# A change to a kernel

A Trainium2 kernel in raw Bass. Each change is traced through the code before it is run; then its result is given, and at the end why.

## The inputs

From the reference program:

~~~python
D_MODEL = 2048
BATCH = 1
SEQ = 256
DEPTH = 1
DN_HEADS = 16
DN_DK = 128
DN_DV = 128
DN_CONV = 4
DN_CHUNK = 64
DN_QK = DN_HEADS * DN_DK
DN_V = DN_HEADS * DN_DV
DA_HEADS = 16
DA_HEAD_DIM = 64
DA_V_DIM = 2 * DA_HEAD_DIM
DA_QK = DA_HEADS * 2 * DA_HEAD_DIM
DA_V = DA_HEADS * DA_V_DIM
Q_BLOCK = 128
D_FF = -(-8 * D_MODEL // (3 * 256)) * 256
DEEPNORM_ALPHA = (2 * DEPTH) ** 0.25
DEEPNORM_BETA = (8 * DEPTH) ** -0.25
LN_EPS = 1e-5
RMS_EPS = 1e-6
IN_SIZES = (DN_QK, DN_QK, DN_V, DN_V, DN_HEADS, DN_HEADS, DA_QK, DA_QK, DA_V, D_MODEL, D_MODEL)
D_IN = sum(IN_SIZES)
kernel_name = 'hybrid_gdn_diffattn_alibi_deepnorm'
_drawn_inputs = setup_inputs
def setup_inputs(seed: int = 0) -> dict:
    key = jax.random.key(seed)
    ks = jax.random.split(key, 16)
    f32 = jnp.float32
    bounds = _partition_bounds()
    def dense(k, shape, fan_in, gain=1.0):
        return jax.random.normal(k, shape, f32) * (gain * fan_in ** -0.5)
    col_scale = np.ones((D_IN,), np.float32)
    col_scale[bounds[2]:bounds[3]] = DEEPNORM_BETA
    col_scale[bounds[8]:bounds[9]] = DEEPNORM_BETA
    x = jax.random.normal(ks[0], (BATCH, SEQ, D_MODEL), f32)
    w_in = dense(ks[1], (DEPTH, D_MODEL, D_IN), D_MODEL) * jnp.asarray(col_scale)
    conv_w = dense(ks[2], (DEPTH, DN_CONV, 2 * DN_QK + DN_V), DN_CONV)
    a_log = jnp.log(jax.random.uniform(ks[3], (DEPTH, DN_HEADS), f32, 1.0, 16.0))
    dt = jnp.exp(jax.random.uniform(ks[4], (DEPTH, DN_HEADS), f32, math.log(1e-3), math.log(1e-1)))
    dt_bias = dt + jnp.log(-jnp.expm1(-dt))
    dn_norm_w = 1.0 + 0.02 * jax.random.normal(ks[5], (DEPTH, DN_DV), f32)
    da_lambda = 0.1 * jax.random.normal(ks[6], (DEPTH, 4, DA_HEAD_DIM), f32)
    da_norm_w = 1.0 + 0.02 * jax.random.normal(ks[7], (DEPTH, DA_V_DIM), f32)
    w_branch_a = dense(ks[8], (DEPTH, DN_V, D_MODEL), DN_V, DEEPNORM_BETA)
    w_branch_b = dense(ks[9], (DEPTH, DA_V, D_MODEL), DA_V, DEEPNORM_BETA)
    w_out = dense(ks[10], (DEPTH, D_MODEL, D_MODEL), D_MODEL, DEEPNORM_BETA)
    ln_g = 1.0 + 0.02 * jax.random.normal(ks[11], (DEPTH, 2, D_MODEL), f32)
    ln_b = 0.02 * jax.random.normal(ks[12], (DEPTH, 2, D_MODEL), f32)
    w_gate = dense(ks[13], (DEPTH, D_MODEL, D_FF), D_MODEL, DEEPNORM_BETA)
    w_up = dense(ks[14], (DEPTH, D_MODEL, D_FF), D_MODEL, DEEPNORM_BETA)
    w_down = dense(ks[15], (DEPTH, D_FF, D_MODEL), D_FF, DEEPNORM_BETA)
    return {'x': x, 'w_in': w_in, 'conv_w': conv_w, 'a_log': a_log, 'dt_bias': dt_bias,
            'dn_norm_w': dn_norm_w, 'da_lambda': da_lambda, 'da_norm_w': da_norm_w,
            'w_branch_a': w_branch_a, 'w_branch_b': w_branch_b, 'w_out': w_out,
            'ln_g': ln_g, 'ln_b': ln_b, 'w_gate': w_gate, 'w_up': w_up, 'w_down': w_down}
def setup_inputs(seed=0):
    import zlib
    import numpy as np
    out = dict(_drawn_inputs(seed))
    spreads = {}
    factors = {'a_log': 3.048, 'dn_norm_w': 8.0, 'da_lambda': 3.354, 'da_norm_w': 8.0}
    for name, (base, spread) in spreads.items():
        noise = np.random.default_rng([zlib.crc32(name.encode()), seed]).standard_normal(out[name].shape)
        drawn = base * np.exp(spread * noise) if base else spread * noise
        out[name] = __import__('jax').numpy.asarray(drawn.astype(out[name].dtype))
    for name, factor in factors.items():
        out[name] = (out[name] * factor).astype(out[name].dtype)
    return out
~~~

## The kernel

This version passes the check below. Parts that the changes do not touch are left out, as marked.

~~~python
import math
from contextlib import ExitStack
import numpy as np
import concourse.bass as bass
from concourse import mybir
F32 = mybir.dt.float32
I32 = mybir.dt.int32
F32R = mybir.dt.float32r
ALU = mybir.AluOpType
ACT = mybir.ActivationFunctionType
X = mybir.AxisListType.X
P = 128
D = 2048
SEQ = 256
TOK = SEQ // P
KC = D // P
HEADS = 16
HB = 4
NB = HEADS // HB
CH = 64
SB = 32
CONV = 4
D_FF = -(-8 * D // (3 * 256)) * 256
NG = 512
TK = 2
CONV_SLOTS = [(8, 10), (16, 18), (24, 26)]
DA_TURN = [{19: 5, 20: 2, 21: 5, 22: 4}, {25: 3, 26: 4, 28: 4, 29: 3, 30: 2}]
DA_TURN_FIRST = [{s: 2 for s in range(8, 16)}, {s: 2 for s in range(16, 24)}]
HEAD_SLOTS = [0, 6, 12, 18]
PV_SLOTS = [5, 11, 17, 23]
OH_SLOTS = [9, 15, 21, 27]
OT2_SLOTS = [11, 17, 23, 29]
CONV_LINKS, BUILD_LINKS, SCAN_LINKS, DA_LINKS = 12, 14, 7, 25
OT_SLOTS = (12, 14)
TURN = range(1, 7)
TURN_HI = 8
GAIN = (11, 13)
XP = [(0, 2), (2, 4), (4, 8), (8, 12), (12, 16)]
HALVED = 2
ROWS = range(2, 6)
WARM = 2
LATE_LO = 4
ROUNDS = 5
TPG = KC // TK
RING = 4
AHEAD = 3
ALPHA = 2.0 ** 0.25
LAMBDA_INIT = 0.8 - 0.6 * math.exp(0.0)
LN_EPS = 1e-5
RMS_EPS = 1e-6
FG = D_FF // NG
PIECES = [(0, 4), (4, 8), (8, FG)]
BODY = 4 * TPG
N_DN, N_DA = 0, NB * BODY
N_GB = N_DA + NB * BODY
N_BR = N_GB + BODY
N_OUT = N_BR + 2 * BODY
N_FFN = N_OUT + BODY
N_TILES = N_FFN + 2 * TPG * FG + 4 * (D_FF // P // TK)
LEVELS = 6
CONST = {}
# ... lines 62 to 66 left out
NCONST = _at
PARAM = {}
# ... lines 69 to 72 left out
NPARAM = _at
SC = {"beta": (0, 8), "eg": (8, 16), "tail": (16, 24), "g": (24, 32), "glo": (32, 40)}
NSC = 40
NCUR = 24
DS = {"e": (0, 8), "rinv": (8, 16), "rk": (16, 24), "ss": (24, 32), "qs": (32, 40), "os": (40, 48), "rs": (48, 56)}
NDS = 56
def build(nc, xT, xrow, weights, w_ab, consts, early, params, lam_in, ln_in, out):
    ctx = ExitStack()
    def sb(name, shape, dt=F32):
        return ctx.enter_context(nc.sbuf_tensor(name, shape, dt))
    def sem(name):
        return ctx.enter_context(nc.semaphore(name))
    with ctx:
# ... lines 86 to 88 left out
        def tmp(name, shape):
            return dn.enter_context(nc.sbuf_tensor(name, shape, F32))
        cT = tmp("cT", [P, 3, HB, SEQ])
        decm = tmp("decm", [P, 8, P])
        AT = tmp("AT", [P, 8, P])
        QKT = tmp("QKT", [P, 8, P])
        TTf = tmp("TTf", [P, 8, P])
        T = tmp("T", [P, 8, CH])
# ... lines 97 to 105 left out
        S = tmp("S", [P, HB, P])
        zs = tmp("zs", [P, 2, NG])
        g_hi, g_lo = (dn.enter_context(nc.sbuf_tensor(n, [P, 8, P], F32R)) for n in ("g_hi", "g_lo"))
        g_r = dn.enter_context(nc.sbuf_tensor("g_r", [P, TOK * HEADS], F32R))
# ... lines 110 to 123 left out
        sm = sb("sm", [P, 72])
        after_r = sb("after_r", [P, P], F32R)
        dsm = sb("dsm", [P, NDS])
        half = sb("half", [P, 8])
# ... lines 128 to 131 left out
        lnmv = sb("lnmv", [P, TOK, 2])
# ... lines 133 to 144 left out
        pg = [[ctx.enter_context(nc.psum_tensor(f"pg{a}{t}", [P, NG], F32)) for t in range(TOK)] for a in range(2)]
        B = [ctx.enter_context(nc.psum_tensor(f"B{i}", [P, NG], F32)) for i in range(4)]
        def c(name):
            a, b = CONST[name]
            return cst[:, a:b]
        def s_(name):
            a, b = SC[name]
            return cur[:, a:b]
# ... lines 153 to 155 left out
        C8 = [b[:, 0:8 * SB].rearrange("p (h d) -> p h d", h=8) for b in B]
        def conv_bank(kind, half):
            return B[1 if kind == 0 and half else 0]
        def bc(ap, n):
            return ap.unsqueeze(2).broadcast_to([P, ap.shape[1], n])
        def rep(ap, m):
            return ap.unsqueeze(1).broadcast_to([P, m, ap.shape[1]])
        def d_(name):
            a, b = DS[name]
            return dsm[:, a:b]
        def by_body(ap):
            return ap.rearrange("p (j h) -> p j h", h=HB)
        def flat(ap):
            return ap.rearrange("p a b -> p (a b)")
        def units(buf):
            return buf[:, :, :, :].rearrange("p t h d -> p (t h) d")
# ... lines 172 to 176 left out
        def xt(a, b):
            return xt4[a // 4][:, a % 4:a % 4 + b - a, :]
# ... lines 179 to 181 left out
        def ring(r):
            return whi[:, r], wlo[:, r]
        def stay(i):
            return [flat(act_b[:, f, 4 * i:4 * i + 4, :]).rearrange("p (k n) -> p k n", k=TK) for f in range(2)]
        def out_at(q):
            return stay(q) if q < RING else ring(q - RING)
        def ffn_at(f):
            return ring(f % RING) if f < RING or f >= TPG else stay(f - RING)
        LAST = 2 * (FG - 8)
        def end_at(s):
            return stay(s - 3 * LAST) if 3 * LAST <= s < 3 * LAST + 2 else ring(s % RING)
# ... lines 193 to 198 left out
        half_full = [sem(f"half_full{i}") for i in range(HALVED)]
        ab_full = sem("ab_full")
        first_hi = sem("first_hi")
        first_lo = sem("first_lo")
        zeros = sem("zeros")
        const_full = sem("const_full")
        ln_full = sem("ln_full")
        lnT_full = sem("lnT_full")
        xres_full = [sem("xres_full0"), sem("xres_full1")]
        xres_used = sem("xres_used")
        out_full = sem("out_full")
        x_hi = sem("x_hi")
        x_lo = sem("x_lo")
        once = """pe_passed pe_ab pe_abT act_ab2 dve_ab2 act_abT dve_two pe_sc0 act_pro dve_pro dve_sc0 act_tot dve_lam act_lam
            dve_lnT dve_x1 pe_x1T act_x1f act_x1T dve_x1T pe_y act_beta act_var dve_var act_root act_sig act_xn pro_chain ln_chain""".split()
        counted = """pe_conv dve_conv act_silu dve_cw act_tap
            dve_g rows pe_dt act_decay pe_ktok act_sqk dve_ktail pe_kk dve_at dve_t act_tt pe_p dve_p pe_t
            pe_p21 act_p21 pe_x21 act_x21 pe_v dve_v pe_kq dve_qk
            pe_z dve_vn pe_so act_s act_o0 pe_ks dve_r pe_o1 dve_o1 pe_qtok act_osq act_sqq
            dve_oh pe_oT act_oT dve_oT
            dve_qkT pe_s dve_s1 dve_mx act_exp dve_pd pe_pT act_pT pe_pv act_oss dve_oh2 pe_oT2
            act_oT2 dve_oT2 dve_m pe_mT dve_turn act_mT dve_mT dve_qs pool_rs dve_ss pool_rinv dve_os pool_os pool_chain conv_chain build_chain scan_chain da_chain gain_chain""".split()
        N = {n: sem(n) for n in once + counted}
        class Chain:
            def __init__(self, eng, sm_, base=0):
                self.eng, self.sem, self.base, self.n = eng, sm_, base, 0
            def mark(self, ins):
                self.n += 1
                ins.then_inc(self.sem, 1)
                return self.base + self.n
            def until(self, count):
                self.eng.wait_ge(self.sem, count)
            def __call__(self, ins):
                self.until(self.mark(ins))
        def hi(buf, k, n, t0=0, t1=SEQ):
            return buf[:, 0, bass.ds(k, n), t0:t1]
        def lo(buf, k, n, t0=0, t1=SEQ):
            return buf[:, 1, bass.ds(k, n), t0:t1]
        def ffn_walk(eng, up, down):
            n, g, cnt = N_FFN, 4 * NB + 2 + NB + 2, NB
            up(n, g, cnt, None)
            with eng.Fori(1, 4) as f:
                up(n + 2 * TPG * f, g + f, cnt + f, (act_x, 4 * (f - 1)), f - 1)
# ... lines 242 to 258 left out
        def _(sp):
            def x_in(i):
                a, b = XP[i]
                sp.dma_start(xt(a, b), xT[a // 4, :, a % 4:a % 4 + b - a, :]).then_inc(xt_full[i], 16)
            def w_in(i):
                if i < HALVED:
                    sp.dma_start(raw[:, i, 0], weights[i][:, 0:NG]).then_inc(half_full[i], 16)
                    sp.dma_start(raw[:, i, 1], weights[i][:, NG:2 * NG]).then_inc(raw_full[i], 16)
                else:
                    sp.dma_start(raw[:, i].rearrange("p k n -> p (k n)"), weights[i]).then_inc(raw_full[i], 16)
            for i in range(4):
                x_in(i)
                w_in(i)
            x_in(4)
            sp.dma_start(w_first, w_ab.rearrange("p (k c) -> p k c", c=2 * HEADS)).then_inc(ab_full, 16)
            total = weights.shape[0]
            def later(m, rs=range(RING)):
                for r in rs:
                    sp.wait_ge(hi_done, RING * m + r - RING + 1)
                    sp.wait_ge(lo_done, RING * m + r - RING + 1)
                    sp.dma_start(raw[:, r].rearrange("p k n -> p (k n)"),
                                 weights[bass.ds(RING * m + r, 1)].rearrange("o p n -> (o p) n")
                                 ).then_inc(raw_full[r], 16)
            out_m = N_OUT // RING
            later(1, range(0, 2))
            sp.dma_start(cst[:, :], consts).then_inc(const_full, 16)
            sp.dma_start(par[:, :], params).then_inc(const_full, 16)
            sp.dma_start(vda[:, 0, 0:4 * CH], lam_in).then_inc(const_full, 16)
            later(1, range(2, RING))
            with sp.Fori(2, out_m) as m:
                later(m)
            sp.wait_ge(N["dve_oT2"], 1 + HEADS)
            sp.dma_start(ln_rows, ln_in[0, 0, :, :].rearrange("a (c p) -> (a c) p", p=P)).then_inc(lnT_full, 16)
            for g in range(2):
                sp.dma_start(xres[g], xrow[g]).then_inc(xres_full[g], 16)
            for i in range(6):
                later(out_m + i)
                if i == 1:
                    sp.wait_ge(N["dve_m"], 1 + NB)
                if 1 <= i < 5:
                    a = slice((i - 1) * NG, i * NG)
                    sp.dma_start(lnp[:, :, a], ln_in[0, :, :, a]).then_inc(ln_full, 16)
                if i in (3, 5):
                    g = (i + 1) // 2
                    sp.wait_ge(xres_used, g - 1)
                    sp.dma_start(xres[g % 2], xrow[g]).then_inc(xres_full[g % 2], 16)
            at = out_m + 6
            with sp.Fori(at, total // RING) as m:
                later(m)
            sp.wait_ge(N["dve_x1"], 8)
            sp.dma_start(lnp, ln_in[1]).then_inc(ln_full, 16)
            for i in range(8):
                t, cq = divmod(i, 4)
                sp.wait_ge(N["dve_x1"], 8 + i + 1)
                sp.dma_start(out[0, t * P:(t + 1) * P, cq * NG:(cq + 1) * NG], y[:, t, cq * NG:(cq + 1) * NG]
                             ).then_inc(out_full, 16)
            sp.wait_ge(out_full, 16 * 8)
        @block.tensor
        def _(pe):
            def mm(o, l, r, start=True, stop=True):
                return nc.tensor.matmul(o, l, r, start=start, stop=stop)
# ... lines 320 to 350 left out
            def half_tile(m, at, x, k0, pair, t, first, last):
                pe.wait_ge(hi_done, m + 1)
                pe.wait_ge(lo_done, m + 1)
                for k in range(TK):
                    xh = x[:, 0, k0 + k, t * P:(t + 1) * P]
                    xl = x[:, 1, k0 + k, t * P:(t + 1) * P]
                    mm(pg[pair][t][:, :], xh, at[0][:, k, :], first and k == 0, False)
                    mm(pg[pair][t][:, :], xh, at[1][:, k, :], False, False)
                    end = mm(pg[pair][t][:, :], xl, at[0][:, k, :], False, last and k == TK - 1)
                return end
# ... lines 361 to 387 left out
            def x_ready(s):
                need = {4: 4, 6: 5}
                if s in need:
                    pe.wait_ge(x_hi, need[s])
                    pe.wait_ge(x_lo, need[s])
            def turn_conv(j, kind, half):
                pe.wait_ge(evac[[0, 1, 0][kind]], 2 * j + [1, 1, 2][kind])
                pe.wait_ge(N["dve_conv"], 1 + 6 * j + 2 * kind + (0 if kind == 0 else half))
                if kind == half == 0 and not isinstance(j, int):
                    pe.wait_ge(N["act_sqq"], 1 + j)
# ... lines 398 to 407 left out
            def dn_conv(j, s):
                for kind, slots in enumerate(CONV_SLOTS):
                    for half in range(2):
                        if s == (slots[0] if kind == 0 else slots[half]):
                            turn_conv(j, kind, half)
            def waits_end():
                pe.sem_inc(N["pe_passed"], 1)
            def sub(q):
                return slice(q * SB, (q + 1) * SB)
# ... lines 417 to 543 left out
            def da_mix(j, s):
# ... lines 545 to 553 left out
                for h, s0 in enumerate(HEAD_SLOTS):
# ... lines 555 to 564 left out
                    if s == s0 + 4:
                        pe.wait_ge(N["dve_pd"], 1 + HB * j + h + 1)
                        pe.wait_ge(N["dve_oT2"], 1 + HB * j + max(h - 1, 0))
                        pe.wait_ge(N["dve_oT"], 1 + 2 * NB)
                        for i in range(3):
                            last = nc.tensor.transpose(B[0][:, i * P:(i + 1) * P], pr[:, 0, i * P:(i + 1) * P], ident)
                        last.then_inc(N["pe_pT"], 1)
                for h in range(HB):
                    if s == OT2_SLOTS[h]:
                        pe.wait_ge(N["dve_oh2"], 1 + HB * j + h + 1)
                        pe.wait_ge(N["dve_oT2"], 1 + HB * j + h)
                        pe.wait_ge(N["act_pT"], 1 + HB * j + min(h + 2, HB))
                        pe.wait_ge(N["dve_oT"], 1 + 2 * NB)
# ... lines 578 to 580 left out
            def turn_rows(cnt, n):
                pe.wait_ge(N["dve_m"], 1 + cnt + 1)
                pe.wait_ge(N["dve_mT"], 1 + cnt)
                for t in range(TOK):
                    for i in range(4):
                        last = nc.tensor.transpose(B4[t][:, i, :], hraw[:, t, i * P:(i + 1) * P], ident)
                last.then_inc(N["pe_mT"], 1)
            def body(n, g, a, mixes=(), before=None):
                for i in range(4):
                    pair = i % 2
                    pe.wait_ge(evac[pair], g + i // 2)
                    for q in range(TPG):
                        s = i * TPG + q
                        if before:
                            before(s)
                        gemm_tile(n + s, s, a, TK * q, pair, q == TPG - 1)
                        for mix in mixes:
                            mix(s)
# ... lines 599 to 622 left out
            def pair_of_groups(n, g, regs, x1=False):
                if x1:
                    first_up(n, g)
                for i in range(1 if x1 else 0, 2):
                    pe.wait_ge(evac[i], g)
                    for q in range(TPG):
                        gemm_tile(n + i * TPG + q, q, regs[i], TK * q, i, q == TPG - 1)
            pe.wait_ge(N["dve_oT2"], 1 + HEADS)
            g0 = 4 * NB + 2
            pair_of_groups(N_BR, g0, (act_a, act_b))
            with pe.Fori(1, NB) as j:
                pair_of_groups(N_BR + 2 * TPG * j, g0 + j, (act_a, act_b))
            def merged_ready(s):
                if s in (0, TPG - 2):
                    pe.wait_ge(N["dve_mT"], 1 + NB - (s == 0))
            def turn_x1(t, cq):
                i = 4 * t + cq
                pe.wait_ge(N["act_xn"], i + 1)
                if i >= 4:
                    pe.wait_ge(N["act_x1f"], i - 3)
                for q in range(4):
                    last = nc.tensor.transpose(B4[i % 4][:, q, :],
                                               y[:, t, (4 * cq + q) * P:(4 * cq + q + 1) * P], ident)
                last.then_inc(N["pe_x1T"], 1)
# ... lines 647 to 665 left out
            def up(n, g, cnt, place, cq=None):
                pair_of_groups(n, g, (act_a, act_a), isinstance(n, int) and n == N_FFN)
            def down(piece, n, g, tiles, buf, cnt, place):
                pe.wait_ge(N["dve_mT"], 1 + cnt - 1)
                for i in range(4):
                    pe.wait_ge(evac[i % 2], g + i // 2)
# ... lines 672 to 681 left out
                    for q in range(tiles):
                        if piece == 2 and i == 0 and q == tiles - 2:
                            pe.wait_ge(N["dve_mT"], 1 + cnt)
                        gemm_tile(n + tiles * i + q, tiles * i + q, buf, TK * q, i % 2, q == tiles - 1)
                        if piece == 2 and i == 0 and q == 1:
# ... lines 687 to 689 left out
        def _(act):
            def copy(o, i, scale=1.0):
                return nc.scalar.activation(o, i, ACT.Copy, scale=scale)
            def split(n, s):
                if isinstance(n, int) and n + s + AHEAD >= N_TILES:
                    return
                rounds, r = divmod(s + AHEAD, RING)
                act.wait_ge(raw_full[r], (16 // RING) * n + 16 * (rounds + 1))
                act.wait_ge(tile_used, n + s)
                copy(whi[:, r], raw[:, r]).then_inc(hi_done, 1)
            def split_to(m, used, at):
                act.wait_ge(raw_full[m % RING], 16 * (m // RING + 1))
                act.wait_ge(tile_used, used)
                copy(at[0], raw[:, m % RING]).then_inc(hi_done, 1)
            def x_in(i):
                a, b = XP[i]
                act.wait_ge(xt_full[i], 16)
                copy(act_x[:, 0, a:b, :], xt(a, b)).then_inc(x_hi, 1)
            def w_in(i):
                if i < HALVED:
                    act.wait_ge(half_full[i], 16)
                    copy(whi[:, i, 0], raw[:, i, 0]).then_inc(first_hi, 1)
                    act.wait_ge(raw_full[i], 16)
                    copy(whi[:, i, 1], raw[:, i, 1]).then_inc(hi_done, 1)
                else:
                    act.wait_ge(raw_full[i], 16)
                    copy(whi[:, i], raw[:, i]).then_inc(hi_done, 1)
# ... lines 717 to 751 left out
            def rows_out(pair, dst, func=ACT.Copy, scale=1.0):
                for t in range(TOK):
                    last = nc.scalar.activation(dst(t), pg[pair][t][:, :], func, scale=scale)
                last.then_inc(evac[pair], 1)
            def dn_evac(n, i, j):
                act.wait_ge(tile_used, n)
                if i < 3:
                    act.wait_ge(N["pe_conv"], 1 + 6 * j + 2 * i)
                    rows_out(i % 2, lambda t: hraw[:, t, :])
                else:
                    act.wait_ge(N["dve_oh"], 1 + 2 * j)
                    rows_out(1, lambda t: zs[:, t, :], ACT.Silu)
            def dn_conv(j, s):
                for kind, slots in enumerate(CONV_SLOTS):
                    if s in slots:
                        half = slots.index(s)
                        act.wait_ge(N["pe_conv"], 1 + 6 * j + 2 * kind + half + 1)
                        if half == 0:
                            act.wait_ge(N[("pe_ks", "pe_v", "pe_qtok")[kind]], 1 + (1, 2, 1)[kind] * j)
# ... lines 771 to 839 left out
            def body(n, evac_fn, mixes=()):
                for s in range(BODY):
                    split(n, s)
                    for mix in mixes:
                        mix(s)
                    if s % TPG == TPG - 1:
                        evac_fn(n + s + 1, s // TPG)
# ... lines 847 to 866 left out
            def da_mix(j, s):
# ... lines 868 to 876 left out
                for h, s0 in enumerate(HEAD_SLOTS):
# ... lines 878 to 887 left out
                    if s == OT2_SLOTS[h]:
                        act.wait_ge(N["pe_oT2"], 1 + HB * j + h + 1)
                        copy(hi(act_b, HB * j + h, 1), B[0][:, 0:SEQ].unsqueeze(1)).then_inc(N["act_oT2"], 1)
            body(N_DA, lambda n, i: da_evac(n, i, 0, True),
                 [lambda s: dn_scan(NB - 1, s, True)])
# ... lines 893 to 895 left out
            def gb_evac(n, i):
                act.wait_ge(tile_used, n)
                rows_out(i % 2, lambda t: gates[:, 1, t, NG * i:NG * i + NG], ACT.Copy if i < 2 else ACT.Sigmoid)
            def gates_late(s):
                if 24 <= s < 30:
                    a, i = divmod(s - 24, 4)
                    if s == 24:
                        act.wait_ge(evac[0], 4 * NB + 2)
                        act.wait_ge(evac[1], 4 * NB + 1)
                    g = gates[:, a, :, NG * i:NG * i + NG]
                    nc.scalar.activation(g, g, ACT.Sigmoid).then_inc(N["act_sig"], 1)
            body(N_GB, gb_evac, [lambda s: da_mix(NB - 1, s), gates_late])
            def turn_rows(n, place):
                buf, k = place
                act.wait_ge(N["pe_mT"], 1 + n + 1)
                for t in range(TOK):
                    copy(hi(buf, k, 4, t * P, (t + 1) * P), B4[t]).then_inc(N["act_mT"], 1)
            def split_turned(n, place):
                act.wait_ge(N["dve_turn"], 1 + n + 1)
                copy(hi(*place, 4), turned).then_inc(N["act_mT"], 2)
            def pair_of_groups(n, after):
                for s in range(2 * TPG):
                    split(n, s)
                    if s == TURN_HI and after:
                        after()
            pair_of_groups(N_BR, None)
            with act.Fori(1, NB) as j:
                pair_of_groups(N_BR + 2 * TPG * j, lambda: split_turned(j - 1, (act_x, 4 * (j - 1))))
            def normalize(i, t, cq):
                act.wait_ge(N["act_var"], TOK * i + t + 1)
                yv = y[:, t, cq * NG:(cq + 1) * NG]
                nc.scalar.activation(yv, yv, ACT.Identity, bias=sm[:, 60 + t:61 + t], scale=sm[:, 58 + t:59 + t]
                                     ).then_inc(N["act_xn"], 1)
            def gain_x1(t, cq):
                i = 4 * t + cq
                act.wait_ge(N["pe_x1T"], i + 1)
                if i == 0:
                    act.wait_ge(N["dve_lnT"], 1)
                if i >= 4:
                    act.wait_ge(N["dve_x1T"], i - 3)
                for q in range(4):
                    k = 4 * cq + q
                    last = nc.scalar.activation(xf[i % 4][:, q, :], B4[i % 4][:, q, :], ACT.Identity,
                                                bias=lnT[:, KC + k:KC + k + 1], scale=lnT[:, k:k + 1])
                last.then_inc(N["act_x1f"], 1)
            def round_x1(t, cq):
                i = 4 * t + cq
                act.wait_ge(N["act_x1f"], i + 1)
                copy(act_a[:, 0, 4 * cq:4 * cq + 4, t * P:(t + 1) * P], xf[i % 4]).then_inc(N["act_x1T"], 1)
            def split_ffn(f):
                split_to(N_FFN + f, N_FFN + f - TPG + 1, ffn_at(f))
            for s in range(2 * TPG + 5):
                split(N_OUT, s)
                if s == 1:
                    turn_rows(0, (act_x, 4 * (NB - 1)))
            for q in range(TPG):
                split_to(N_OUT + 3 * TPG + q, N_OUT + min(2 * TPG + 5 + q, 3 * TPG), out_at(q))
            split_ffn(0)
            split_ffn(1)
            normalize(0, 0, 0)
            normalize(0, 0, 1)
            split_ffn(2)
            normalize(0, 0, 2)
            normalize(0, 0, 3)
            gain_x1(0, 0)
            round_x1(0, 0)
            split_ffn(3)
            for cq in range(1, 4):
                gain_x1(0, cq)
                split_ffn(cq + 3)
                round_x1(0, cq)
            normalize(0, 1, 0)
            normalize(0, 1, 1)
            split_ffn(7)
            gain_x1(1, 0)
            normalize(0, 1, 2)
            round_x1(1, 0)
            gain_x1(1, 1)
            normalize(0, 1, 3)
            round_x1(1, 1)
            for cq in range(2, 4):
                gain_x1(1, cq)
                round_x1(1, cq)
            for f in range(8, 12):
                split_ffn(f)
            def up(n, g, cnt, place, cq=None):
                first = isinstance(n, int) and n == N_FFN
                for s in range(TPG - 1 if first else 0, 2 * TPG):
                    if not first or s > TPG:
                        split(n, s)
                    if s == TURN_HI and place:
                        split_turned(cnt - 2, place)
                    if s == TPG - 1:
                        act.wait_ge(tile_used, n + TPG)
                        act.wait_ge(N["dve_m"], 1 + cnt)
                        if first:
                            act.wait_ge(N["dve_x1T"], 8)
                        for t in range(TOK):
                            last = nc.scalar.activation(vda[:, t, :], pg[0][t][:, :], ACT.Silu)
                        last.then_inc(evac[0], 1)
            def down(piece, n, g, tiles, buf, cnt, place):
                for s in range(4 * tiles):
                    if piece < 2:
                        split(n, s)
                    elif s + AHEAD < 4 * tiles:
                        split_to(n + s + AHEAD, n + min(s, 3 * tiles), end_at(s + AHEAD))
                    if piece < 2 and s == TURN_HI:
                        split_turned(cnt - 2, place)
                    if piece == 2 and s == 1:
                        turn_rows(1, place)
                    if piece == 2 and s == 3 * tiles:
                        nc.scalar.activation(sm[:, 66:67], sm[:, 56:57], ACT.Sqrt)
            ffn_walk(act, up, down)
            for t in range(TOK):
                act.wait_ge(N["dve_var"], t + 1)
                nc.scalar.activation(sm[:, 58 + t:59 + t], sm[:, 56 + t:57 + t], ACT.Sqrt).then_inc(N["act_root"], 1)
        @block.gpsimd
        def _(pool):
            G = nc.gpsimd
            for n in counted:
                pool.sem_inc(N[n], 1)
            ch = Chain(pool, N["pool_chain"], 1)
            def root(o, x):
                a = half[:, 0:x.shape[1]]
                for i in range(3):
                    ch(G.tensor_tensor(a, o, o, ALU.mult))
                    ch(G.tensor_tensor(a, a, x, ALU.mult))
                    ch(G.tensor_scalar(a, a, -0.5, 1.5, ALU.mult, ALU.add))
                    last = G.tensor_tensor(o, a, o, ALU.mult)
                    if i < 2:
                        ch(last)
                return last
            for j in range(NB + 1):
                if j > 0:
                    pool.wait_ge(N["dve_qs"], 1 + j)
                    root(d_("rs"), d_("qs")).then_inc(N["pool_rs"], 1)
                if j < NB:
                    pool.wait_ge(N["dve_ss"], 1 + j + 1)
                    ch(root(d_("rk"), d_("ss")))
                    G.tensor_tensor(d_("rinv"), d_("rk"), d_("ss"), ALU.mult).then_inc(N["pool_rinv"], 1)
            for i in range(HEADS):
                pool.wait_ge(N["dve_os"], 1 + i + 1)
                root(sm[:, 48:50], sm[:, 42:44]).then_inc(N["pool_os"], 1)
        @block.vector
        def _(dve):
            V = nc.vector
            def tt(o, a, b, op):
                return V.tensor_tensor(o, a, b, op)
            def ts(o, a, s1, op0, s2=None, op1=None):
                if op1 is None:
                    return V.tensor_scalar(o, a, s1, None, op0)
                return V.tensor_scalar(o, a, s1, s2, op0, op1)
            def stt(o, a, s, b, op0, op1):
                return V.scalar_tensor_tensor(out=o, in0=a, scalar=s, in1=b, op0=op0, op1=op1)
            def seed(o, x):
                return ts(o.bitcast(I32), x.bitcast(I32), -0.5, ALU.mult, float(0x5F3759DF), ALU.add)
            def split(n, s):
                if isinstance(n, int) and n + s + AHEAD >= N_TILES:
                    return
                r = (s + AHEAD) % RING
                dve.wait_ge(hi_done, n + s + AHEAD + 1)
                dve.wait_ge(tile_used, n + s)
                tt(wlo[:, r], raw[:, r], whi[:, r], ALU.subtract).then_inc(lo_done, 1)
            def split_to(m, used, at):
                dve.wait_ge(hi_done, m + 1)
                dve.wait_ge(tile_used, used)
                tt(at[1], raw[:, m % RING], at[0], ALU.subtract).then_inc(lo_done, 1)
# ... lines 1063 to 1066 left out
            def x_in(i):
                a, b = XP[i]
                dve.wait_ge(x_hi, i + 1)
                tt(act_x[:, 1, a:b, :], xt(a, b), act_x[:, 0, a:b, :], ALU.subtract).then_inc(x_lo, 1)
            def w_in(i):
                if i < HALVED:
                    dve.wait_ge(first_hi, i + 1)
                    tt(wlo[:, i, 0], raw[:, i, 0], whi[:, i, 0], ALU.subtract).then_inc(first_lo, 1)
                    dve.wait_ge(hi_done, i + 1)
                    tt(wlo[:, i, 1], raw[:, i, 1], whi[:, i, 1], ALU.subtract).then_inc(lo_done, 1)
                else:
                    dve.wait_ge(hi_done, i + 1)
                    tt(wlo[:, i], raw[:, i], whi[:, i], ALU.subtract).then_inc(lo_done, 1)
# ... lines 1080 to 1105 left out
                    V.tensor_copy(after_r[:, :], c("after"))
# ... lines 1107 to 1151 left out
            def g_next(j):
                dve.wait_ge(N["rows"], 1 + j)
                V.tensor_copy(gcur[:, :].unsqueeze(1), scal[:, bass.ds(j, 1), NCUR:NSC]).then_inc(N["dve_g"], 1)
            def dn_conv(j, s):
# ... lines 1156 to 1161 left out
                for kind, slots in enumerate(CONV_SLOTS):
# ... lines 1163 to 1165 left out
                    link = Chain(dve, N["conv_chain"], 1 + CONV_LINKS * j + 2 * (2 * kind + half))
                    dve.wait_ge(N["act_tap"], 1 + 6 * j + 2 * kind + half + 1)
                    for back in range(1, CONV):
                        for i in range(2):
# ... lines 1170 to 1177 left out
            def dn_build(j, s, ch):
# ... lines 1179 to 1182 left out
                if s == 13:
# ... lines 1184 to 1188 left out
                    ch(tt(d_("e"), d_("e"), s_("beta"), ALU.mult))
                    seed(d_("rk"), d_("ss")).then_inc(N["dve_ss"], 1)
                if s == 14:
                    dve.wait_ge(N["act_decay"], 1 + j + 1)
# ... lines 1193 to 1227 left out
                if s in (20, 22):
                    t = (s - 20) // 2
                    dve.wait_ge(N["pe_v"], 1 + 2 * j + t + 1)
                    if t == 0:
                        dve.wait_ge(N["pool_rinv"], 1 + j + 1)
                    tt(vr[:, t], B4[0], bc(d_("rinv")[:, HB * t:HB * (t + 1)], P), ALU.mult).then_inc(N["dve_v"], 1)
                if s in (28, 29):
# ... lines 1235 to 1238 left out
            def dn_scan(j, s, ch, alone=False):
# ... lines 1240 to 1256 left out
                if s == 6:
# ... lines 1258 to 1263 left out
                    ch(stt(d_("qs"), d_("os"), 1.0 / P, d_("qs"), ALU.mult, ALU.add))
                    seed(d_("rs"), d_("qs")).then_inc(N["dve_qs"], 1)
                if s == 10:
                    dve.wait_ge(N["pool_rs"], 1 + j + 1)
                    for t in range(TOK):
                        tt(od[:, t], od[:, t], bc(d_("rs")[:, HB * t:HB * (t + 1)], P), ALU.mult
# ... lines 1270 to 1275 left out
            def body(n, mixes=()):
                for s in range(BODY):
                    split(n, s)
                    for mix in mixes:
                        mix(s)
            def chained(name, base, fn, j, links, slots=BODY, **more):
                ch = Chain(dve, N[name], 1 + base)
                def run(s):
                    fn(j, s, ch, **more)
                    if s == slots - 1:
                        assert ch.n == links, (name, ch.n)
                return run
# ... lines 1288 to 1292 left out
            def da_mix(j, s, ch):
# ... lines 1294 to 1297 left out
                for h, s0 in enumerate(HEAD_SLOTS):
                    if s == s0:
# ... lines 1300 to 1307 left out
                        ch(V.tensor_reduce(sm[:, 26:28], pr[:, :, P:3 * P], X, ALU.max))
                        ts(sm[:, 28:32], sm[:, 24:28], -1.0, ALU.mult).then_inc(N["dve_mx"], 1)
                    if s == s0 + 2:
                        dve.wait_ge(N["act_exp"], 1 + HB * j + h + 1)
# ... lines 1312 to 1320 left out
                for h in range(HB):
                    if s == PV_SLOTS[h]:
                        dve.wait_ge(N["act_oss"], 1 + HB * j + h + 1)
                        ch(ts(sm[:, 42:44], sm[:, 40:42], 1.0 / P, ALU.mult, RMS_EPS, ALU.add))
                        seed(sm[:, 48:50], sm[:, 42:44]).then_inc(N["dve_os"], 1)
                    if s == OH_SLOTS[h]:
                        dve.wait_ge(N["pool_os"], 1 + HB * j + h + 1)
                        dve.wait_ge(N["pe_oT2"], 1 + HB * j + h)
                        ch(tt(oh[:, :, :], B[3][:, 0:SEQ].rearrange("p (t d) -> p t d", t=TOK), bc(sm[:, 48:50], P),
# ... lines 1330 to 1332 left out
                    if s == OT2_SLOTS[h]:
                        dve.wait_ge(N["act_oT2"], 1 + HB * j + h + 1)
                        tt(lo(act_b, HB * j + h, 1), B[0][:, 0:SEQ].unsqueeze(1), hi(act_b, HB * j + h, 1), ALU.subtract
                           ).then_inc(N["dve_oT2"], 1)
            blocks_in = hraw[:, :, :].rearrange("p t (c b x) -> p t c b x", c=4, x=SB)
            def blocks_out(dst):
                return dst.rearrange("p c (t a x) -> p t c a x", t=TOK, x=SB)
# ... lines 1340 to 1360 left out
            def turn_rows(cnt, place):
                buf, k = place
                for t in range(TOK):
                    dve.wait_ge(N["act_mT"], 1 + 2 * cnt + t + 1)
                    ins = tt(lo(buf, k, 4, t * P, (t + 1) * P), B4[t], hi(buf, k, 4, t * P, (t + 1) * P), ALU.subtract)
                ins.then_inc(N["dve_mT"], 1)
            def turn_blocks(cnt, s, place):
                if s == TURN[0]:
                    dve.wait_ge(N["dve_m"], 1 + cnt + 1)
                    dve.wait_ge(N["act_mT"], 1 + 2 * cnt)
                if s in TURN:
                    at = 3 * (s - TURN[0])
# ... lines 1373 to 1376 left out
                    if s == TURN[-1]:
                        ins.then_inc(N["dve_turn"], 1)
                if s == TURN_HI + 1:
                    dve.wait_ge(N["act_mT"], 1 + 2 * cnt + 2)
                    tt(lo(*place, 4), turned, hi(*place, 4), ALU.subtract).then_inc(N["dve_mT"], 1)
            def branch(n, j, turn):
                for s in range(2 * TPG):
# ... lines 1384 to 1386 left out
                    if s == TPG - 1:
                        dve.wait_ge(tile_used, n + s + 1)
                        dve.wait_ge(N["dve_qkT"], 1 + 2 * NB)
                        dve.wait_ge(N["dve_turn"], 1 + j)
                        for t in range(TOK):
                            ins = tt(hraw[:, t, :], pg[0][t][:, :], gates[:, 0, t, bass.ds(NG * j, NG)], ALU.mult)
                        ins.then_inc(evac[0], 1)
                    if s == 2 * TPG - 1:
# ... lines 1395 to 1398 left out
                        dve.wait_ge(evac[1], 4 * NB + 2 + j + 1)
                        tt(hraw[:, :, :], hraw[:, :, :], vda[:, :, :], ALU.add).then_inc(N["dve_m"], 1)
            dve.wait_ge(N["act_sig"], 6)
            branch(N_BR, 0, False)
# ... lines 1403 to 1415 left out
                        for b in range(4):
                            ins = V.transpose(lnT[b * SB:(b + 1) * SB, :], ln_rows[:, b * SB:(b + 1) * SB])
                        ins.then_inc(N["dve_lnT"], 1)
                if g == 2:
                    for q in range(AHEAD, TPG):
                        split_to(N_OUT + 3 * TPG + q, N_OUT + 3 * TPG, out_at(q))
                dve.wait_ge(tile_used, N_OUT + (g + 1) * TPG)
                dve.wait_ge(xres_full[g % 2], 16 * (g // 2 + 1))
                for t in range(TOK):
                    ins = stt(y[:, t, g * NG:(g + 1) * NG], xres[g % 2][:, t, :], ALPHA, pg[g % 2][t][:, :],
                              ALU.mult, ALU.add)
                ins.then_inc(evac[g % 2], 1)
                dve.wait_ge(evac[g % 2], 4 * NB + 2 + NB + g // 2 + 1)
                for t in range(TOK):
                    ins = V.bn_stats(lnst[:, t, g, :], y[:, t, g * NG:(g + 1) * NG])
                ins.then_inc(xres_used, 1)
            lnc = Chain(dve, N["ln_chain"])
            def mean_var(t):
                lnc(V.bn_aggr(lnmv[:, t, :], lnst[:, t, :, :].rearrange("p g s -> p (g s)")))
                lnc(ts(sm[:, 56 + t:57 + t], lnmv[:, t, 1:2], LN_EPS, ALU.add))
                lnc(seed(sm[:, 58 + t:59 + t], sm[:, 56 + t:57 + t]))
            def newton(t):
                a, o, x = sm[:, 64:65], sm[:, 58 + t:59 + t], sm[:, 56 + t:57 + t]
                lnc(stt(a, o, -0.5, o, ALU.mult, ALU.mult))
                lnc(tt(a, a, x, ALU.mult))
                lnc(stt(o, a, 1.5, o, ALU.add, ALU.mult))
            def shift(t):
                stt(sm[:, 60 + t:61 + t], lnmv[:, t, 0:1], -1.0, sm[:, 58 + t:59 + t], ALU.mult, ALU.mult
                    ).then_inc(N["act_var"], 1)
            def finish(t):
                def centre(cq):
                    a = slice(cq * NG, (cq + 1) * NG)
                    return lnc.mark(stt(y[:, t, a], y[:, t, a], lnmv[:, t, 0:1], lnp[:, 0, a], ALU.subtract, ALU.mult))
                o, x, tmp = sm[:, 58 + t:59 + t], sm[:, 56 + t:57 + t], sm[:, 64:65]
                lnc(V.bn_aggr(lnmv[:, t, :], lnst[:, t, :, :].rearrange("p g s -> p (g s)")))
                ts(x, lnmv[:, t, 1:2], LN_EPS, ALU.add).then_inc(N["dve_var"], 1)
                centre(0)
                centre(1)
                dve.wait_ge(N["act_root"], t + 1)
                dve.wait_ge(N["dve_var"], t + 1)
                k = lnc.mark(V.reciprocal(o, o))
                centre(2)
                lnc.until(k)
# ... lines 1459 to 1467 left out
            def split_x1(t, cq):
                i = 4 * t + cq
                dve.wait_ge(N["act_x1T"], i + 1)
                tt(act_a[:, 1, 4 * cq:4 * cq + 4, t * P:(t + 1) * P], xf[i % 4],
                   act_a[:, 0, 4 * cq:4 * cq + 4, t * P:(t + 1) * P], ALU.subtract).then_inc(N["dve_x1T"], 1)
            def split_ffn(f):
                split_to(N_FFN + f, N_FFN + f - TPG + 1, ffn_at(f))
            def last_group(t):
                yv = y[:, t, 3 * NG:4 * NG]
                ins = stt(yv, xres[1][:, t, :], ALPHA, pg[1][t][:, :], ALU.mult, ALU.add)
                if t == 1:
                    ins.then_inc(evac[1], 1)
                    dve.wait_ge(evac[1], 4 * NB + 2 + NB + 2)
                else:
                    lnc(ins)
                lnc(V.bn_stats(lnst[:, t, 3, :], yv))
                mean_var(t)
            dve.wait_ge(N["pe_y"], 1)
            dve.wait_ge(xres_full[1], 32)
            last_group(0)
            for _ in range(3):
                newton(0)
            shift(0)
            split_ffn(0)
            split_ffn(1)
            split_ffn(2)
            split_x1(0, 0)
            split_ffn(3)
            dve.wait_ge(tile_used, N_FFN)
            last_group(1)
            split_x1(0, 1)
            newton(1)
            newton(1)
            split_ffn(4)
            split_x1(0, 2)
            newton(1)
            shift(1)
            split_ffn(5)
            split_x1(0, 3)
            split_ffn(6)
            split_ffn(7)
            for cq in range(4):
                split_x1(1, cq)
            for f in range(8, 12):
                split_ffn(f)
            def up(n, g, cnt, place, cq=None):
                first = isinstance(n, int) and n == N_FFN
                for s in range(TPG + 1 if first else 0, 2 * TPG):
                    split(n, s)
                    if place:
                        turn_blocks(cnt - 1, s, place)
                    if cq is not None and s in GAIN:
                        t, a = GAIN.index(s), bass.ds(NG * cq, NG)
                        dve.wait_ge(ln_full, 64)
                        dve.wait_ge(N["pe_x1T"], 8)
                        tt(y[:, t, a], y[:, t, a], lnp[:, 0, a], ALU.mult).then_inc(N["gain_chain"], 1)
                        dve.wait_ge(N["gain_chain"], 1 + TOK * cq + t + 1)
                        tt(y[:, t, a], y[:, t, a], lnp[:, 1, a], ALU.add).then_inc(N["dve_x1"], 1)
                dve.wait_ge(tile_used, n + 2 * TPG)
                dve.wait_ge(evac[0], g + 1)
                dve.wait_ge(N["pe_mT"], 1 + 1)
                dve.wait_ge(N["dve_turn"], cnt)
                for t in range(TOK):
                    ins = tt(hraw[:, t, :], pg[1][t][:, :], vda[:, t, :], ALU.mult)
                ins.then_inc(N["dve_m"], 1)
                dve.wait_ge(N["dve_m"], 1 + cnt + 1)
                dve.sem_inc(evac[1], 1)
            def down_half(piece, n, g, i, tiles, cnt, place):
# ... lines 1536 to 1580 left out
            def down(piece, n, g, tiles, buf, cnt, place):
                if piece == 2:
                    down_last(n, g, tiles, cnt, place)
                else:
                    for i in range(2):
                        down_half(piece, n, g, i, tiles, cnt, place)
# ... lines 1587 to 1593 left out
    def put(name, a):
        out[:, slice(*CONST[name])] = a
# ... lines 1596 to 1615 left out
def _tiles(w):
    k, n = w.shape
    return w.reshape(k // (TK * P), TK, P, n // NG, NG).transpose(3, 0, 2, 1, 4).reshape(n // NG, k // (TK * P), P, TK * NG)
def kernel(**inputs):
# ... lines 1620 to 1639 left out
    def ups(f0, f1):
        for f in range(f0, f1):
            stream.append(wg[f])
            stream.append(wu[f])
    def down(p):
        f0, f1 = PIECES[p]
        for g in range(4):
            stream.append(wd[g][2 * f0:2 * f1])
# ... lines 1648 to 1655 left out
    def wide(v):
        return np.broadcast_to(v.reshape(1, -1), (P, v.size))
# ... lines 1658 to 1670 left out
    for name, v in data.items():
        arrays["in_" + name] = np.ascontiguousarray(v)
        aps.append(nc.dram_tensor("in_" + name, v.shape, mybir.dt.from_np(v.dtype), kind="ExternalInput").ap())
    aps.append(nc.dram_tensor("out", (1, SEQ, D), F32, kind="ExternalOutput").ap())
# ... lines 1675 to 1678 left out
~~~

## The check

Each version is built for the chip and then run in the instruction-level simulator with its race detector on. The run must end, and the outputs must be finite and agree with the reference within bounds. A version can fail by a data race, a semaphore race, a deadlock, NaN or inf, wrong values, a read of memory that it has not written, or a refusal by the build. The simulator fills memory that was never written with NaN and refuses most reads of bytes that still belong to an earlier tile. The race detector takes semaphore waits and drains, with what follows from them, as order. Queue order serves between TensorE's matmuls and transposes, except in the row-tile case below; on another engine it does not order a compute instruction's write after an earlier compute instruction's read, whatever the distance. It also counts as data races, when nothing orders them, two engines on one PSUM bank and 32-partition quadrant, reads included; two matmuls from different row tiles of one tiling mode into one bank and quadrant; and two Pool instructions in which different Q7 cores both read or both write the same 16 partitions, the cores being counted from each operand's start partition. A wait on an engine's compute instruction covers its earlier compute instructions. Most reads of SBUF or PSUM bytes last written under another tensor's name are refused, padding included.

## Change 1, to the kernel above

~~~diff
--- before.py
+++ after.py
@@ -217,7 +217,7 @@
             pe_z dve_vn pe_so act_s act_o0 pe_ks dve_r pe_o1 dve_o1 pe_qtok act_osq act_sqq
             dve_oh pe_oT act_oT dve_oT
             dve_qkT pe_s dve_s1 dve_mx act_exp dve_pd pe_pT act_pT pe_pv act_oss dve_oh2 pe_oT2
-            act_oT2 dve_oT2 dve_m pe_mT dve_turn act_mT dve_mT dve_qs pool_rs dve_ss pool_rinv dve_os pool_os pool_chain conv_chain build_chain scan_chain da_chain gain_chain""".split()
+            act_oT2 dve_oT2 dve_m pe_mT dve_turn act_mT dve_mT dve_qs pool_rs dve_ss pool_rinv dve_os pool_os dve_seed pool_chain conv_chain build_chain scan_chain da_chain gain_chain""".split()
         N = {n: sem(n) for n in once + counted}
         class Chain:
             def __init__(self, eng, sm_, base=0):
@@ -962,17 +962,19 @@
             split_ffn(3)
             for cq in range(1, 4):
                 gain_x1(0, cq)
-                split_ffn(cq + 3)
+                if cq < 3:
+                    split_ffn(cq + 3)
                 round_x1(0, cq)
+            split_ffn(6)
             normalize(0, 1, 0)
-            normalize(0, 1, 1)
             split_ffn(7)
             gain_x1(1, 0)
+            round_x1(1, 0)
+            normalize(0, 1, 1)
             normalize(0, 1, 2)
-            round_x1(1, 0)
             gain_x1(1, 1)
+            round_x1(1, 1)
             normalize(0, 1, 3)
-            round_x1(1, 1)
             for cq in range(2, 4):
                 gain_x1(1, cq)
                 round_x1(1, cq)
@@ -1036,6 +1038,12 @@
             for i in range(HEADS):
                 pool.wait_ge(N["dve_os"], 1 + i + 1)
                 root(sm[:, 48:50], sm[:, 42:44]).then_inc(N["pool_os"], 1)
+            pool.wait_ge(N["dve_seed"], 1 + 1)
+            pool.wait_ge(N["act_var"], 1 + 1)
+            ch(root(sm[:, 59:60], sm[:, 57:58]))
+            k = half[:, 0:1]
+            ch(G.tensor_tensor(k, lnmv[:, 1, 0:1], sm[:, 59:60], ALU.mult))
+            G.tensor_scalar(sm[:, 61:62], k, -1.0, 0.0, ALU.mult, ALU.add).then_inc(N["act_var"], 1)
         @block.vector
         def _(dve):
             V = nc.vector
@@ -1434,6 +1442,8 @@
                 lnc(V.bn_aggr(lnmv[:, t, :], lnst[:, t, :, :].rearrange("p g s -> p (g s)")))
                 lnc(ts(sm[:, 56 + t:57 + t], lnmv[:, t, 1:2], LN_EPS, ALU.add))
                 lnc(seed(sm[:, 58 + t:59 + t], sm[:, 56 + t:57 + t]))
+                if t == 1:
+                    dve.sem_inc(N["dve_seed"], 1)
             def newton(t):
                 a, o, x = sm[:, 64:65], sm[:, 58 + t:59 + t], sm[:, 56 + t:57 + t]
                 lnc(stt(a, o, -0.5, o, ALU.mult, ALU.mult))
@@ -1496,12 +1506,8 @@
             dve.wait_ge(tile_used, N_FFN)
             last_group(1)
             split_x1(0, 1)
-            newton(1)
-            newton(1)
             split_ffn(4)
             split_x1(0, 2)
-            newton(1)
-            shift(1)
             split_ffn(5)
             split_x1(0, 3)
             split_ffn(6)
~~~

### Trace

1. Hunks in order.
 - Semaphore list: adds `dve_seed` to `counted`.
 - ACT, x1 section: `split_ffn(6)` moves after `round_x1(0, 3)`; `round_x1(1, 0)` moves ahead of `normalize(0, 1, 1)`; `round_x1(1, 1)` moves ahead of `normalize(0, 1, 3)`. Touches `xf`, `act_a`, `y`, and the counts of `act_xn`, `act_x1f`, `act_x1T`, `hi_done`.
 - Pool, after the head loop: waits on `dve_seed` and `act_var`, three Newton steps on `sm[:, 59:60]` with `half[:, 0:1]`, a product with `lnmv[:, 1, 0:1]`, a write of `sm[:, 61:62]`, an increment of `act_var`.
 - DVE `mean_var`: `dve.sem_inc(N["dve_seed"], 1)` when t is 1.
 - DVE main sequence: three `newton(1)` and `shift(1)` removed.

2. `dve_seed`: is its base right? Pool runs `for n in counted: pool.sem_inc(N[n], 1)`, so it starts at 1. DVE adds 1 in `mean_var(1)`, giving 2. Pool waits `1 + 1`, which is 2. The increment is a sequencer instruction, and the Trainium skill's PSUM page warns that such an increment does not signal completion of earlier engine work. Here the line before is `lnc(seed(...))`, and `Chain.__call__` marks the seed and waits for its count, so the seed, the variance in column 57 and the `bn_aggr` have landed before the increment issues. That part closes.

3. Pool scratch: can the new `root` overwrite `half` while the last head's final multiply still reads it? Program order on Pool does not settle that, since the final `root(sm[:, 48:50], ...)` only increments `pool_os` and is not waited on by Pool. For head 15, `pool_os` reaches 17, and DVE waits `1 + HB * 3 + 3 + 1` = 17 in `da_mix` at `OH_SLOTS[3]`, well before `last_group(1)`. DVE's later `dve_seed` increment then orders the new root after it. Inside the new block, `ch(root(...))` waits on the last multiply, `ch(G.tensor_tensor(k, ...))` waits on the product, and the final `tensor_scalar` reads a landed `k`. `pool_chain` has base 1, matching its membership in `counted`.

4. Operand legality: `sm`, `half` and `lnmv` are SBUF tensors on 128 partitions, all fp32, so Pool may read and write them. `lnmv[:, 1, 0:1]` is written by `bn_aggr` in `mean_var(1)`. `half` and `sm` are the same names as their earlier use. The arithmetic also matches: `root` multiplies o by 1.5 minus 0.5·x·o², as `newton` did, and the last line gives minus mean times root, as `shift` did.

5. `act_var`: what base has it? The name stands in `once`, in the line `pe_y act_beta act_var dve_var ...`; it is not in `counted`. The start-up loop of Pool therefore gives it nothing, and it starts at 0. The consumer agrees: `act.wait_ge(N["act_var"], TOK * i + t + 1)` with i equal to 0 waits 1 for t=0 and 2 for t=1, with no leading `1 +`.

6. Increments of `act_var` before the change: `shift(0)` gives 1, `shift(1)` gives 2. After the change: `shift(0)` gives 1, and the only other printed increment is the final Pool `tensor_scalar(...).then_inc(N["act_var"], 1)`.

7. The Pool wait is `pool.wait_ge(N["act_var"], 1 + 1)`, so a value of 2. When `shift(0)` has completed the value is 1. The increment to 2 belongs to the Pool instruction that stands after this wait on the same queue, behind the root and the product. Pool waits for its own later instruction.

8. Could a left-out line supply the missing count? If some earlier hidden instruction raised `act_var`, the t=0 wait for 1 in `normalize` would not stand for `shift(0)` in the version that passes, and columns 58 and 60 would be read unguarded. If the tail of `finish` (partly left out) raised it, that would come after the FFN: `finish` uses `dve_var` and `act_root` and belongs to the output norm. To get there DVE must pass its four `split_x1(1, cq)`, the first of which waits `act_x1T` at 5.

9. Does the stall reach the other engines? ACT runs through `split_ffn(6)` and then `normalize(0, 1, 0)`, which waits `act_var` at 2. ACT stops there with `act_xn` at 4 and `act_x1T` at 4. PE's `turn_x1(1, 0)` waits `act_xn` at 5 and stops when reached. DVE completes `split_ffn(4)`, `split_x1(0, 2)`, `split_ffn(5)`, `split_x1(0, 3)`, `split_ffn(6)`, then `split_ffn(7)` waits `hi_done` for tile `N_FFN + 7`, which ACT issues only after `normalize(0, 1, 0)`. DVE stops. SP later waits on `dve_x1` at 8, which needs the FFN `up` calls. Nothing outside the circle can raise `act_var`.

10. ACT reorder, for completeness: ACT's new order places `round_x1(0, 3)` before `split_ffn(6)`. DVE does `split_x1(0, 3)` before `split_ffn(6)`, so the orders agree. `gain_x1(1, 0)` still follows `normalize(0, 1, 0)`, and `round_x1` waits `act_x1f` at its own index. `gain_x1(1, 0)` waits `dve_x1T` at 1, supplied by `split_x1(0, 0)`. No new circle comes from the moves themselves.

11. Removed DVE block: `newton(1)` used `sm[:, 64:65]` through `lnc`, whose counts are taken as the chain goes, so no hard-coded total goes stale. Later `finish` uses `lnc.mark`, relative too.

12. Is an earlier data or semaphore race met first? On `act_var` the two increments are by DVE and by Pool, the second behind a wait that never opens, so no ambiguous wait is reached. The new Pool accesses are never issued.

13. Forecast: the wait of step 7 is certain on every schedule. Pool holds at `act_var` 2 with the value at 1, ACT at `normalize(0, 1, 0)`, then DVE at `split_ffn(7)`. The off-by-one comes from giving a `once` semaphore the base of a `counted` one. The expected result is a hang.

Verdict before the run: it deadlocks (chance of passing: 3 in 100).

### Result

The version deadlocked.

~~~text
DeadlockException: Deadlock detected!
simulate(): machine quiescent with 18 timeline(s) still parked — deadlock:
  core 0 I-11178: parked on SemWait { wait: SyncWait { sync_type: semaphore, id: 151, ant_name: Some("act_var"), wait_mode: sem_ge_imm, wait_value: Some(2), wait_reg: None }, receive_overhead_ns: 35 }
  core 0 I-13315: parked on SemWait { wait: SyncWait { sync_type: semaphore, id: 104, ant_name: Some("hi_done"), wait_mode: sem_ge_imm, wait_value: Some(392), wait_reg: None }, receive_overhead_ns: 11 }
  core 0 I-252: parked on SemWait { wait: SyncWait { sync_type: semaphore, id: 104, ant_name: Some("hi_done"), wait_mode: sem_ge_reg, wait_value: None, wait_reg: Some("SP_tmp_218") }, receive_overhead_ns: 0 }
[cut]
~~~

## Trying a fix

Steps 5 to 7 found it: `act_var` is in `once`, so its base is 0. The wait for 2 on `act_var` parks at 1, and the two `hi_done` waits, one for 392, follow from ACT's stop; the list is cut. The repair can wait for `shift(0)` alone, a count of 1.

~~~diff
--- before.py
+++ after.py
@@ -1040,5 +1040,5 @@
                 root(sm[:, 48:50], sm[:, 42:44]).then_inc(N["pool_os"], 1)
             pool.wait_ge(N["dve_seed"], 1 + 1)
-            pool.wait_ge(N["act_var"], 1 + 1)
+            pool.wait_ge(N["act_var"], 1)
             ch(root(sm[:, 59:60], sm[:, 57:58]))
             k = half[:, 0:1]
~~~

`shift(0)` raises `act_var` to 1, Pool passes, and its last `tensor_scalar` gives the 2 that `normalize(0, 1, 0)` awaits. That increment is ordered after the one the t=0 wait counts, so the two engines' increments do not race. The new risk is that the Pool accesses to `half`, `lnmv` and `sm`, and the ACT reorder after `normalize(0, 1, 0)` against left-out lines of PE, now run for the first time. `dve_seed` and ACT's later counts seem to order them, so a pass is likely. Chance of passing: 90 in 100.

The patched version passed the check.

The run confirms that `shift(0)` opens the wait for 1 and that Pool's increment then lets ACT go on. The simulator found no race or wrong value in the ACT moves and the Pool block, which ran together and not alone; the patched version was not run on a chip. The patch cures the fault and keeps the whole change. The printed lines show no second place to mend.

## Why change 1 failed

The rule comes from the code: a `once` count starts at 0, and a wait on it can be opened only by increments that do not depend on that wait, which rules out one that the waiting engine issues afterwards. Before the change DVE issued both `shift(0)` and `shift(1)`, and Pool did not wait on `act_var`. A chip would hang too (not run): the Trainium skill's hang page lists unsatisfiable semaphore waits as a cause.

The trace in hindsight. Step 7 decided it, resting on step 5's base of 0 and step 6's count of the increments; these hold.

Recounted: `N_FFN` is 384, so step 9's stop of DVE at `split_ffn(7)` is a wait for 384 + 8 = 392. `pool_os` reaches 17, and `1 + HB * 3 + 3 + 1` is 17. Step 9 names only SP's later wait on `dve_x1`; the message shows SP already parked on `hi_done`, likely in `later`, before that line.

Step 8 reasoned about partly left-out lines of `finish`, with an argument from the passing code; the deadlock settles that no hidden line supplies the count in time. The patched version settles, for the simulator, the doubts of steps 2, 3 and 10 about the `dve_seed` increment, Pool's scratch and ACT's new order.

To carry over. When work moves to another engine behind a new wait, look up the semaphore's starting value in its own list and count the increments that can arrive while the wait is still closed, leaving out those that the waiting engine issues afterwards and those that another engine can issue only once the wait has opened.
